# A change to a kernel

A Trainium2 kernel in raw Bass. Each change is traced through the code before it is run; then its result is given, and at the end why.

## The inputs

From the reference program:

~~~python
D_MODEL = 1024
BATCH = 1
SEQ = 512
DEPTH = 2
DEC_BATCH = 1
DEC_SEQ = 256
PAST_LEN = 128
GRID_W = 64
HEAD_DIM = 64
D_MIX = D_MODEL
A_HEADS = 4
A_DIM = A_HEADS * HEAD_DIM
A_LORA_W = 32
A_LORA_A = 32
A_LORA_G = 64
B_HEADS = 8
B_DIM = B_HEADS * HEAD_DIM
NA_KH_MAX = 8
NA_KW = 16
C_DIM = D_MIX - A_DIM - B_DIM
C_GROUPS = C_DIM // HEAD_DIM
HY_ORDER = 2
HY_BANDS = 16
HY_EMB = 1 + 2 * HY_BANDS
HY_FF = 64
HY_FAST_DECAY_PCT = 0.3
HY_SLOW_DECAY_PCT = 1.5
HY_TARGET = 1e-2
D_FF = 2816
NORM_EPS = 1e-5
GN_EPS = 64e-5
A_COLS = 3 * A_DIM + 2 * A_LORA_W + 2 * A_LORA_A + A_LORA_G
B_COLS = 3 * B_DIM
C_COLS = (HY_ORDER + 1) * C_DIM
N_PROJ = A_COLS + B_COLS + C_COLS
kernel_name = 'hybrid_bidir_rwkv7_natten2d_hyena_encoder'
~~~

The reference program's inputs, by name, type and shape:

~~~text
x_prompt: float32 [1, 512, 1024]
x_sample: float32 [1, 256, 1024]
norm_ffn1: float32 [2, 1024]
ffn1_w_in: float32 [2, 1024, 5632]
ffn1_w_out: float32 [2, 2816, 1024]
norm_mix: float32 [2, 1024]
w_in: float32 [2, 1024, 3264]
rwkv_mu: float32 [2, 960]
rwkv_w0: float32 [2, 2, 256]
rwkv_w_up: float32 [2, 2, 32, 256]
rwkv_a0: float32 [2, 2, 256]
rwkv_a_up: float32 [2, 2, 32, 256]
rwkv_g_up: float32 [2, 64, 256]
rwkv_k_k: float32 [2, 256]
rwkv_k_a: float32 [2, 256]
rwkv_r_k: float32 [2, 4, 64]
rwkv_ln_g: float32 [2, 256]
rwkv_ln_b: float32 [2, 256]
na_rpb: float32 [2, 8, 15, 31]
na_out_norm: float32 [2, 512]
hy_conv_w: float32 [2, 3, 768]
hy_conv_b: float32 [2, 768]
hy_ff_w1: float32 [2, 33, 64]
hy_ff_b1: float32 [2, 64]
hy_ff_w2: float32 [2, 64, 64]
hy_ff_b2: float32 [2, 64]
hy_ff_w3: float32 [2, 64, 1024]
hy_sin_freq: float32 [2, 64]
hy_bias: float32 [2, 2, 256]
hy_out_norm: float32 [2, 256]
w_out: float32 [2, 1024, 1024]
norm_ffn2: float32 [2, 1024]
ffn2_w_in: float32 [2, 1024, 5632]
ffn2_w_out: float32 [2, 2816, 1024]
final_norm: float32 [1024]
~~~

## The kernel

This version passes the check below. Parts that the changes do not touch are left out, as marked.

~~~python
from contextlib import ExitStack
import numpy as np
import concourse.bass as bass
# ... lines 4 to 9 stand in the diff
P = 128
LAYERS = 2
D = 1024
KT = D // P
SEQ, DEC = 512, 256
T = SEQ + DEC
SEGS = [(0, SEQ), (SEQ, DEC)]
HALF = T // 2
FF = 2816
FT = FF // P
# ... lines 20 to 22 left out
A_TILES, C_TILES, QK_TILES, V_TILES = 8, 6, 8, 4
PROJ_TILES = A_TILES + C_TILES + QK_TILES + V_TILES
OUT_TILES = D // P
FF_BLOCKS = [(0, 8), (8, 8), (16, 6)]
FF_USES = 2 * FT + len(FF_BLOCKS) * OUT_TILES
RAWS, SPLITS = 3, 4
USES = FF_USES + PROJ_TILES + OUT_TILES + FF_USES
CH = 64
CHUNKS = T // CH
HB = CHUNKS // 2
NORM_EPS, GN_EPS = 1e-5, 64e-5
DECAY_SCALE = -float(np.exp(-0.5))
# ... lines 35 to 43 left out
POFF = {}
# ... lines 45 to 49 left out
SOFF = {}
NSMALL = 0
for _name, _n in SCOLS:
    SOFF[_name] = NSMALL
# ... lines 54 to 56 left out
COFF = {}
# ... lines 58 to 64 left out
HWOFF = {"w1": 0, "w2": 64, "w3": 128, "skip": 1152}
# ... lines 66 to 73 left out
        self.sem, self.count, self.sent = sem, {k: i + 1 for i, k in enumerate(keys)}, 0
        assert len(self.count) == len(keys)
    def at(self, *key):
        return self.sem, self.count[key]
    def inc(self, *key):
        self.sent += 1
        assert self.count[key] == self.sent, (key, self.count[key], self.sent)
        return self.sem, 1
def build(nc, xT, wa, par_d, small_d, const_d, hy_d, hw_d, outT):
    with ExitStack() as ctx:
        def sem(name):
            return ctx.enter_context(nc.semaphore(name))
        ctx.enter_context(nc.sbuf_tensor("fence", [P, 212000], mybir.dt.uint8))
        class Region:
            def __init__(self, at, end):
                self.at, self.end = (at + 31) // 32 * 32, end
            def __call__(self, name, shape, dtype=F32):
                t = nc.alloc_sbuf_tensor_at(name, shape, dtype, offset=self.at)
                self.at += (4 * int(np.prod(shape[1:])) + 31) // 32 * 32
                assert self.at <= self.end, (name, self.at, self.end)
                return t
        LIMIT = 229368
        TILE = 4 * T
# ... lines 97 to 101 left out
        dpar = fix("dpar", [P, 20])
        eps = fix("eps", [P, 2])
        small = fix("small", [P, NSMALL])
# ... lines 105 to 107 left out
        Z_MIXED = Z_SPLIT + 2 * SPLITS * 4 * KT * P
# ... lines 109 to 123 left out
        rw = Region(Z_MIXED + 2 * TILE, LIMIT)
        kk = rw("kk", [P, 2, T])
        ksum = rw("ksum", [P, 2, T])
        vtok = rw("vtok", [P, 2, CHUNKS, CH])
        pa = rw("pa", [P, A_TILES, T])
        tmp_at = rw.at
        tmp = rw("tmp", [P, 4, T])
        rt = Region(tmp_at, rw.at)
# ... lines 132 to 140 stand in the diff
        query = rb("query", [P, 2, CHUNKS, CH])
# ... lines 142 to 151 stand in the diff
        qT = aft("qT", [P, 4, T])
        kT = aft("kT", [P, 4, T])
        vta = aft("vta", [P, 6, 512])
# ... lines 155 to 158 left out
        bias = na("bias", [P, 8, 16, 64])
# ... lines 160 to 187 left out
        ps = ctx.enter_context(nc.psum_tensor("ps", [P, 8, 512], F32))
# ... lines 189 to 196 left out
        s_mhi, s_m, s_fin = sem("mixed_high_ready"), sem("mixed_split_ready"), sem("final_ready")
        s_fo, s_xup = sem("out_product_ready"), sem("x_updated")
        s_pj, s_raw, s_mixd = sem("proj_ready"), sem("raw_copied"), sem("raw_mixed")
        s_qk, s_qkc = sem("qkv_ready"), sem("qkv_copied")
        s_vstep, s_astep = sem("vector_step"), sem("scalar_step")
        s_bp, s_bv = sem("bias_products"), sem("bias_placed")
        s_sc, s_sm, s_pr, s_pn = sem("scores_ready"), sem("scores_biased"), sem("exp_done"), sem("probs_normed")
# ... lines 204 to 209 stand in the diff
        def layer_keys(fn):
            return [(l,) + k for l in L for k in fn()]
        def k_rp():
            out = []
# ... lines 214 to 231 stand in the diff
        def k_rv():
            out = []
# ... lines 234 to 242 stand in the diff
            for i in range(2):
                out += [("rk", i), ("done", i)]
            return out
# ... lines 246 to 265 left out
        rp, ra_, rv = (Events(sem(n), layer_keys(k)) for n, k in
# ... lines 267 to 269 left out
        def prm(name, i=0, rows=P):
            c = POFF[name] + i
            return par[0:rows, c:c + 1]
        def cs(name, p0=0, p1=P):
            return cst[p0:p1, COFF[name]:COFF[name] + dict(CCOLS)[name]]
        def mask(m):
            o = COFF["masks"] + CH * m
            return cst[:, o:o + CH].unsqueeze(1).broadcast_to([P, HB, CH])
        def eye_b(n=HB):
            return cs("eye").unsqueeze(1).broadcast_to([P, n, CH])
        def bank(b, n=512):
            return ps[:, b, 0:n]
        def units(b):
            return ps[:, b, 0:HALF].rearrange("p (c t) -> p c t", t=CH)
        def wide_units(b):
            return ps[:, b:b + 2, 0:HALF].rearrange("p b (c a t) -> p b c a t", a=2, t=CH)
# ... lines 286 to 295 stand in the diff
            return tab[:, kt, 256 * (ft - 4):256 * (ft - 4) + 256:2]
        def chain(d, s):
            out = [(s if d == 0 else 7 - s, 0)]
# ... lines 299 to 301 left out
        def x_count(l, part):
            return 112 * l + {0: 0, 2: 48, 1: 64}[part]
# ... lines 304 to 339 left out
        def _(sp):
            sp.dma_start(x[:, :, :], xT).then_inc(s_x, 16)
            sp.dma_start(cst[:, :], const_d).then_inc(s_const, 16)
            def load_tile(n):
                if n >= RAWS:
                    sp.wait_ge(s_w, n - RAWS + 1)
                k = tile_k(n) * P
                sp.dma_start(wring[:, n % RAWS, :, :].rearrange("p k m -> p (k m)")[:, 0:k],
                             wa[n // USES, n % USES][:, 0:k]).then_inc(s_wa[n % RAWS], 16)
            for l in L:
                if l:
# ... lines 351 to 357 stand in the diff
                    flat = t[:, :, :].rearrange("p a b -> p (a b)") if len(t.shape) == 3 else t[:, :]
                    sp.dma_start(flat, hy_d[:, HOFF[n]:HOFF[n] + dict(HCOLS)[n]]).then_inc(s_hy, 16)
                sp.dma_start(altrow[:, :], hy_d[0:1, HOFF["altrow"]:HOFF["altrow"] + 512]).then_inc(s_hy, 16)
                sp.dma_start(hwt[:, :], hw_d[l]).then_inc(s_hy, 16)
                for u in range(FF_USES + PROJ_TILES + RAWS, USES):
                    load_tile(USES * l + u)
            sp.wait_ge(s_fin, 1)
            sp.dma_start(outT, hout[:, :, :]).then_inc(s_out, 16)
            sp.wait_ge(s_out, 16)
        @block.tensor
        def _(pe):
            norms = [0]
            gns = [0]
            def mm(out, lhsT, rhs, start=True, stop=True):
                return pe.matmul(out, lhsT, rhs, start=start, stop=stop)
# ... lines 373 to 424 left out
            def proj(l, i):
# ... lines 426 to 432 left out
                for s, (t0, tn) in enumerate(SEGS):
                    for c in range(KT):
                        if i in (0, A_TILES) and s == 0:
# ... lines 436 to 512 stand in the diff
                    pe.wait_ge(*rv.at(l, "ksq", i))
                    for s, (t0, tn) in enumerate(SEGS):
                        m = mm(bank(s, tn), blk, tmp[:, 1, t0:t0 + tn])
                    m.then_inc(*rp.inc(l, "ksq", i))
                    for f in range(2):
                        for c in range(HB):
                            for hd in range(2):
                                r = slice(64 * hd, 64 * hd + 64)
                                t0 = (f * HB + c) * CH
                                m = mm(ps[r, 2 + f, CH * c:CH * c + CH], pa[r, 4 + i, t0:t0 + CH], cs("eye")[r, :])
                    m.then_inc(*rp.inc(l, "vt", i))
# ... lines 524 to 541 stand in the diff
                            for c, col in chain(d, s - 1):
                                for hd in range(2):
# ... lines 544 to 546 left out
                        m.then_inc(*rp.inc(l, "chain", d, s))
                    pe.wait_ge(*rv.at(l, "state", d, 7))
# ... lines 549 to 555 stand in the diff
                            m = mm(units(2 + f), blk, half_cols(olocal, i, f))
                        m.then_inc(*rp.inc(l, "mean", d, i))
                        pe.wait_ge(*ra_.at(l, "osq", d, i))
                        for f in range(2):
                            m = mm(bank(4 + f, HALF), blk, tmp[:, 0, f * HALF:(f + 1) * HALF])
                        m.then_inc(*rp.inc(l, "var", d, i))
                for i in range(2):
                    pe.wait_ge(*rv.at(l, "rk", i))
                    for s, (t0, tn) in enumerate(SEGS):
                        mm(bank(s, tn), blk, tmp[:, 0, t0:t0 + tn])
                        lo = SOFF["g_up"] + P * i
# ... lines 567 to 574 left out
            def filters(l):
# ... lines 576 to 584 left out
                for p in range(6):
                    if p:
                        pe.wait_ge(*hv.at(l, "win", p - 1))
                    for dr in range(2):
                        lo = HWOFF["w3"] + 512 * dr
# ... lines 590 to 759 left out
        def _(sa):
# ... lines 761 to 786 left out
            def norm():
                for f in range(2):
                    sa.wait_ge(s_sum, 2 * norms[0] + f + 1)
                    A(rstd[:, f * HALF:(f + 1) * HALF], bank(6 + f, HALF), ACT.Sqrt,
                      bias=eps[:, 0:1], scale=1.0 / D).then_inc(s_root, 1)
# ... lines 792 to 814 left out
            def copy_raw(l, i, bufs, cap):
                pi = 14 * l + i
                split_to(min(use_base(l, 1) + i + 2, cap))
                for s, (t0, tn) in enumerate(SEGS):
                    sa.wait_ge(s_pj, 2 * pi + s + 1)
# ... lines 820 to 825 stand in the diff
                    for s, (t0, tn) in enumerate(SEGS):
                        m = A(tmp[:, 2, t0:t0 + tn], bank(s, tn), ACT.Sqrt, scale=float(HD))
                    m.then_inc(*ra_.inc(l, "kroot", i))
# ... lines 829 to 854 stand in the diff
                            .then_inc(*ra_.inc(l, "osq", d, i))
                        sa.wait_ge(*rp.at(l, "var", d, i))
                        for f in range(2):
                            m = A(tmp[:, 1, f * HALF:(f + 1) * HALF], bank(4 + f, HALF), ACT.Sqrt, bias=eps[:, 1:2])
                        m.then_inc(*ra_.inc(l, "oroot", d, i))
# ... lines 860 to 880 left out
            def qkv(l, cap):
                for i in range(QK_TILES):
                    split_to(min(use_base(l, 1) + A_TILES + C_TILES + i + 2, cap))
                    sa.wait_ge(s_qk, 14 * l + i + 1)
                    dst = qT if i < 4 else kT
# ... lines 886 to 892 left out
            def attention(l):
                def exps(u):
                    kn = 512 if u % 6 < 4 else 256
                    sa.wait_ge(s_sm, 48 * l + u + 1)
                    b = u % SCB
                    A(sc[:, b, 0:kn], sc[:, b, 0:kn], ACT.Exp, bias=nmax[:, b:b + 1],
                      accum_out=ssum[:, b:b + 1]).then_inc(s_pr, 1)
                def turned(u):
                    hd, i = u // 6, u % 6
# ... lines 902 to 977 left out
        def _(ve):
# ... lines 979 to 981 left out
            TT, TS, STT = ve.tensor_tensor, ve.tensor_scalar, ve.scalar_tensor_tensor
            M, AD, SU = ALU.mult, ALU.add, ALU.subtract
            def step(ins):
                steps[0] += 1
                ins.then_inc(s_vstep, 1)
                ve.wait_ge(s_vstep, steps[0])
# ... lines 988 to 1086 left out
            def flat(t):
                return t.rearrange("p c t -> p (c t)")
            def batch(l, d, i, s, f):
                k, o = (l, "b", d, i), 4 * f
# ... lines 1091 to 1151 stand in the diff
                    TT(tmp[:, 1, :], tmp[:, 0, :], tmp[:, 0, :], M).then_inc(*rv.inc(l, "ksq", i))
                    ve.wait_ge(*rp.at(l, "vt", i))
                    for f in range(2):
                        m = ve.tensor_copy(half_cols(vtok, i, f), units(2 + f))
                    m.then_inc(*rv.inc(l, "vt", i))
                    ve.wait_ge(*ra_.at(l, "kroot", i))
                    step(TS(tmp[:, 2, :], tmp[:, 2, :], 1e-12, None, ALU.max))
                    step(ve.reciprocal(tmp[:, 2, :], tmp[:, 2, :]))
# ... lines 1160 to 1195 stand in the diff
                            for c, col in chain(d, 0):
                                ve.memset(state[:, :, c, :], 0.0)
                        else:
                            ve.wait_ge(*rp.at(l, "chain", d, s))
                        prev = chain(d, s - 1)
                        for c, col in chain(d, s):
# ... lines 1202 to 1204 left out
                            else:
                                got = ps[:, 0, 0:256].rearrange("p (i q t) -> p i q t", i=2, q=2)[:, :, col, :]
                                de = pc[:, :, pcol].unsqueeze(2).broadcast_to([P, 2, CH])
                                step(TT(state[:, :, c, :], got, de, M))
                                m = TT(state[:, :, c, :], state[:, :, c, :], inject[:, :, pcol, :], AD)
# ... lines 1210 to 1215 stand in the diff
                        ve.wait_ge(*rp.at(l, "mean", d, i))
                        ve.wait_ge(*rv.at(l, "oread", d, i))
                        for f in range(2):
                            m = TT(half_cols(olocal, i, f), half_cols(olocal, i, f), units(2 + f), SU)
                        m.then_inc(*rv.inc(l, "ocen", d, i))
                        ve.wait_ge(*ra_.at(l, "oroot", d, i))
# ... lines 1222 to 1388 left out
            for l in L:
# ... lines 1390 to 1398 left out
                split_h("norm_mix")
                zero_pads(raw)
                for i in range(A_TILES):
# ... lines 1402 to 1407 stand in the diff
                    conv_mix(l, i, cap_b)
                for i in range(QK_TILES):
# ... lines 1410 to 1424 left out
def constants():
    c = np.zeros((P, NCONST), np.float32)
    p = np.arange(P)
    row, col = (p % CH)[:, None], np.arange(CH)[None, :]
# ... lines 1429 to 1433 left out
    low, up, same = col < row, col > row, col // 16 == row // 16
# ... lines 1435 to 1458 left out
    for s, (t0, tn) in enumerate(SEGS):
# ... lines 1460 to 1477 left out
    wa, par, small, hw = [], [], [], []
# ... lines 1479 to 1510 left out
    out.update(wa=np.stack(wa), par=np.stack(par), small=np.stack(small),
               const=constants(), hyc=hyena_constants(), hyw=np.stack(hw))
# ... lines 1513 to 1519 left out
    args.append(nc.dram_tensor("outT", (P, KT, T), F32, kind="ExternalOutput").ap())
# ... lines 1521 to 1524 left out
~~~

## The check

Each version is built for the chip and then run in the instruction-level simulator with its race detector on. The run must end, and the outputs must be finite and agree with the reference within bounds. A version can fail by a data race, a semaphore race, a deadlock, NaN or inf, wrong values, a read of memory that it has not written, or a refusal by the build. The simulator fills memory that was never written with NaN and refuses most reads of bytes that still belong to an earlier tile.

## Change 1, to the kernel above

~~~diff
--- before.py
+++ after.py
@@ -4,6 +4,7 @@
 from concourse import mybir
 F32 = mybir.dt.float32
 F32R = mybir.dt.float32r
+BF16 = mybir.dt.bfloat16
 ACT = mybir.ActivationFunctionType
 ALU = mybir.AluOpType
 AX = mybir.AxisListType
@@ -132,9 +133,14 @@
         raw = [rt(f"raw{i}", [P, T + 3]) for i in range(2)]
         nbr = rt("nbr", [P, T + 1])
         ar = rw("ar", [P, CHUNKS, 2, CH])
-        beta = rw("beta", [P, CHUNKS, CH])
-        kap = rw("kap", [P, CHUNKS, CH])
-        scanm = rw("scanm", [P, T + 1])
+        vbd = rw("values_bd", [P, CHUNKS, 2, CH])
+        btok_bd = rw("btok_bd", [P, CHUNKS, 2, CH])
+        Q1_ = rw("Q1", [P, HB, 2, CH])
+        beta_bd = btok_bd
+        xs = Region(16544, 16544 + KT * TILE)
+        Na_bd, Ma_bd, No_bd, G_bd = [xs(n + "_bd", [P, CHUNKS, 2, CH]) for n in ["Na", "Ma", "No", "G"]]
+        Lak_bd = Nb_bd = X_bd = G_bd
+        Q0_bd = Na_bd
         rb = Region(Z, Z_MIXED)
         trans = rb("trans", [P, 2, CHUNKS, CH])
         inject = rb("inject", [P, 2, CHUNKS, CH])
@@ -142,10 +148,18 @@
         olocal = rb("olocal", [P, 2, CHUNKS, CH])
         state = rb("state", [P, 2, CHUNKS, CH])
         pc = rb("pc", [P, 2, CHUNKS])
-        narrow = ["No", "Lak", "Mrb", "Mrk", "Na", "Nb", "Ma", "Mb", "X", "btok", "ktok"]
-        No, Lak, Mrb, Mrk, Na, Nb, Ma, Mb, X, btok, ktok = [
-            [rb(f"{n}{f}", [P, HB, CH]) for f in range(2)] for n in narrow]
-        R, Q = [[rb(f"{n}{f}", [P, HB, 2, CH]) for f in range(2)] for n in ["R", "Q"]]
+        rb.at = (rb.at + 31) // 32 * 32
+        scanm = nc.alloc_sbuf_tensor_at("scanm", [P, T + 1], BF16, offset=rb.at)
+        rb.at += 2 * T + 32
+        ktok_bd = rb("ktok_bd", [P, CHUNKS, 2, CH])
+        kap_bd = ktok_bd
+        Mb_bd = rb("Mb_bd", [P, CHUNKS, 2, CH])
+        alpha_bd = Q1_bd = Mb_bd
+        Na, Ma, No, Mrb, btok, Mrk, X, Nb, Mb = [
+            rb(n, [P, CHUNKS, CH]) for n in ["Na", "Ma", "No", "Mrb", "btok", "Mrk", "X", "Nb", "Mb"]]
+        beta, kap = Nb, Mb
+        R = rb("R", [P, CHUNKS, 2, CH])
+        Q = [rb("Q0", [P, HB, 2, CH]), Q1_]
         aft = Region(Z_AFTER, LIMIT)
         conv = aft("conv", [P, C_TILES, T])
         q_at = aft.at
@@ -204,6 +218,7 @@
         s_tr, s_tc, s_pv, s_pvc = sem("probs_turned"), sem("turned_copied"), sem("attn_out"), sem("attn_out_copied")
         s_g1, s_g2, s_g3, s_g4 = sem("gnorm_squares"), sem("gnorm_sums"), sem("gnorm_root"), sem("gnorm_done")
         s_zero, s_eps, s_out = sem("pads_zeroed"), sem("eps_set"), sem("stored")
+        s_spill, s_back = sem("x_spilled"), sem("x_back")
         L = range(LAYERS)
         DI = [(d, i) for d in range(2) for i in range(2)]
         BATCH = 11
@@ -214,18 +229,31 @@
             for i in range(2):
                 out += [("ksq", i), ("vt", i)]
             for d in range(2):
+                out += [("lora", d, 0)]
                 for i in range(2):
-                    out += [("lora", d, i)] + [("b", d, i, s, f) for s in range(BATCH) for f in range(2)]
+                    for s in range(BATCH):
+                        for f in range(2):
+                            out += [("b", d, i, s, f)]
+                            if (i, s, f) == (0, 7, 1):
+                                out += [("lora", d, 1)]
                 out += [("chain", d, s) for s in range(2, 8)]
                 for i in range(2):
                     out += [("read", d, i), ("mean", d, i), ("var", d, i)]
             return out + [("bonus", i) for i in range(2)]
         def k_ra():
             out = [("kroot", i) for i in range(2)] + [("tanh",)]
+            exps = lambda d, i: [(n, d, i) for n in ("expE", "expL", "expN")]
             for d in range(2):
+                out += [("sig", d, 0)] + exps(d, 0)
                 for i in range(2):
-                    out += [("sig", d, i), ("expE", d, i), ("expL", d, i), ("expN", d, i)]
-                    out += [("copy", d, i, s, f) for s in range(2) for f in range(2)]
+                    out += [("bdf", d, i)]
+                    for s in range(BATCH):
+                        for f in range(2):
+                            out += [("b", d, i, s, f)]
+                            if (i, s, f) == (0, 8, 0):
+                                out += [("sig", d, 1)]
+                            if (i, s, f) == (0, 9, 1):
+                                out += exps(d, 1)
                 for i in range(2):
                     out += [("osq", d, i), ("oroot", d, i)]
             return out
@@ -234,9 +262,18 @@
             for i in range(2):
                 out += [("ksq", i), ("vt", i), ("kk", i)]
             for d in range(2):
+                out += [("cum", d, 0), ("keys", d, 0)]
                 for i in range(2):
-                    out += [("cum", d, i), ("feat", d, i)]
-                    out += [("b", d, i, s, f) for s in range(BATCH) for f in range(2)]
+                    out += [("alpha", d, i), ("beta", d, i), ("feat", d, i)]
+                    for s in range(BATCH):
+                        for f in range(2):
+                            if s in (5, 9):
+                                out += [("first", d, i, s, f)]
+                            out += [("b", d, i, s, f)]
+                            if (i, s, f) == (0, 8, 1):
+                                out += [("cum", d, 1)]
+                            if (i, s, f) == (0, 9, 1):
+                                out += [("keys", d, 1)]
                 out += [("state", d, s) for s in range(1, 8)]
                 for i in range(2):
                     out += [("oread", d, i), ("ocen", d, i), ("onorm", d, i)]
@@ -286,10 +323,9 @@
         def mask3(m):
             o = COFF["masks"] + CH * m
             return cst[:, o:o + CH].unsqueeze(1).unsqueeze(1).broadcast_to([P, 2, HB // 2, CH])
-        def split3(t):
-            return t[:, :, :].rearrange("p (b c) t -> p b c t", b=2)
         def half_cols(t, i, f):
             return t[:, i, f * HB:(f + 1) * HB, :]
+        BLOCKS = [(slice(0, CH), 0), (slice(CH, P), 1)]
         def table(tab, kt, ft):
             if ft < 4:
                 return tab[:, kt, P * ft:P * ft + P]
@@ -351,7 +387,16 @@
                     sp.wait_ge(s_h, 8 * 4 * l)
                 sp.dma_start(par[:, :], par_d[l]).then_inc(s_par, 16)
                 sp.dma_start(small[:, :], small_d[l]).then_inc(s_par, 16)
-                for u in range(FF_USES + PROJ_TILES + RAWS):
+                for u in range(FF_USES + 3):
+                    load_tile(USES * l + u)
+                sp.wait_ge(s_xup, x_count(l, 0) + 48)
+                sp.dma_start(outT, x[:, :, :]).then_inc(s_spill, 16)
+                for u in range(FF_USES + 3, FF_USES + A_TILES + RAWS):
+                    load_tile(USES * l + u)
+                sp.wait_ge(s_spill, 16 * (l + 1))
+                sp.wait_ge(*rv.at(l, "b", 1, 1, BATCH - 1, 1))
+                sp.dma_start(x[:, :, :], outT).then_inc(s_back, 16)
+                for u in range(FF_USES + A_TILES + RAWS, FF_USES + PROJ_TILES + RAWS):
                     load_tile(USES * l + u)
                 sp.wait_ge(s_g4, 6 * l + 4)
                 for t, n in ((hcos, "cos"), (hsin, "sin"), (hdecay, "decay"), (hz, "z")):
@@ -436,77 +481,76 @@
                             pe.wait_ge(s_h, hbase + c + 1)
                         m = mm3(bank(2 * (pi % 2) + s, tn), w_k(w, c), h_k(c, slice(t0, t0 + tn)), c == 0, c == KT - 1)
                     m.then_inc(s_pj, 1)
-            def both(b, lhs, rhs, start=True, stop=True):
+            def both(b, lhs, rhs, lhs2=None, rhs2=None):
                 for c in range(HB):
-                    for hd in range(2):
-                        r = slice(64 * hd, 64 * hd + 64)
-                        m = mm(ps[r, b, CH * c:CH * c + CH], lhs(r, c), rhs(r, c), start, stop)
-                return m
-            def pair(b, lhs, rhs, lhs2, rhs2):
-                for c in range(HB):
-                    for hd in range(2):
-                        r = slice(64 * hd, 64 * hd + 64)
-                        o = ps[r, b, CH * c:CH * c + CH]
-                        mm(o, lhs(r, c), rhs(r, c), True, False)
-                        m = mm(o, lhs2(r, c), rhs2(r, c), False, True)
+                    o = ps[:, b, CH * c:CH * c + CH]
+                    m = mm(o, lhs(c), rhs(c), True, lhs2 is None)
+                    if lhs2:
+                        m = mm(o, lhs2(c), rhs2(c), False, True)
                 return m
             def wide(b, lhs, rhs):
                 for c in range(HB):
-                    for hd in range(2):
-                        r = slice(64 * hd, 64 * hd + 64)
-                        m = mm(ps[r, b + c // 3, P * (c % 3):P * (c % 3) + P], lhs(r, c),
-                               rhs(r, c).rearrange("p a t -> p (a t)"))
+                    m = mm(ps[:, b + c // 3, P * (c % 3):P * (c % 3) + P], lhs(c), rhs(c).rearrange("p a t -> p (a t)"))
                 return m
             def batch(l, d, i, s, f):
                 c0, o = f * HB, 4 * f
-                al = lambda r, c: ar[r, c0 + c, 0, :]
-                arr = lambda r, c: ar[r, c0 + c, :, :]
-                be = lambda r, c: beta[r, c0 + c, :]
-                ka = lambda r, c: kap[r, c0 + c, :]
-                vv = lambda r, c: vtok[r, i, c0 + c, :]
-                ey = lambda r, c: cs("eye")[r, :]
-                B = lambda t: (lambda r, c: t[f][r, c, :])
-                W = lambda t, a: (lambda r, c: t[f][r, c, a, :])
-                WW = lambda t: (lambda r, c: t[f][r, c, :, :])
+                D = lambda t: (lambda c: t[:, c0 + c, :, :].rearrange("p a t -> p (a t)"))
+                B = lambda t: (lambda c: t[:, c0 + c, :])
+                arr = lambda c: ar[:, c0 + c, :, :]
+                vv = lambda c: vtok[:, i, c0 + c, :]
+                RR = lambda c: R[:, c0 + c, :, :]
+                QQ = lambda c: Q[f][:, c, :, :]
+                Q1 = lambda c: Q[f][:, c, 1, :]
+                ey = lambda c: cs("eye")
                 if s:
                     pe.wait_ge(*rv.at(l, "b", d, i, s - 1, f))
+                    pe.wait_ge(*ra_.at(l, "b", d, i, s - 1, f))
                 if s == 0:
-                    both(o, al, be)
-                    wide(o + 1, be, arr)
-                    m = both(o + 3, be, ey)
+                    both(o, D(alpha_bd), B(beta))
+                    wide(o + 1, D(beta_bd), arr)
+                    m = both(o + 3, D(beta_bd), ey)
                 elif s == 1:
-                    wide(o, ka, arr)
-                    both(o + 2, ka, ey)
-                    m = both(o + 3, al, ey)
+                    wide(o, D(kap_bd), arr)
+                    both(o + 2, D(kap_bd), ey)
+                    m = both(o + 3, D(alpha_bd), ey)
                 elif s == 2:
-                    both(o, B(Lak), vv)
-                    both(o + 1, B(Ma), B(Na))
-                    m = both(o + 2, B(Na), B(Ma))
+                    both(o + 1, D(Ma_bd), B(Na))
+                    both(o + 2, D(Na_bd), B(Ma))
+                    m = both(o, D(Lak_bd), vv)
                 elif s == 3:
-                    both(o, B(Nb), B(X))
-                    both(o + 1, B(Mb), B(Nb))
-                    m = both(o + 2, B(Nb), B(Mb))
+                    both(o + 1, D(Mb_bd), B(Nb))
+                    both(o + 2, D(Nb_bd), B(Mb))
+                    m = both(o, D(Nb_bd), B(X))
                 elif s == 4:
-                    both(o, B(Na), B(X))
-                    m = both(o + 1, B(Ma), B(Na))
+                    both(o + 1, D(Ma_bd), B(Na))
+                    m = both(o, D(Na_bd), B(X))
                 elif s == 5:
-                    m = both(o, B(Nb), B(X))
+                    m = both(o, D(Nb_bd), B(X))
                 elif s == 6:
-                    both(o, B(No), B(X))
-                    both(o + 1, B(X), B(No))
-                    m = wide(o + 2, B(X), WW(R))
+                    both(o, D(No_bd), B(X))
+                    both(o + 1, D(X_bd), B(No))
+                    m = wide(o + 2, D(X_bd), RR)
                 elif s == 7:
-                    m = both(o, B(Na), B(Ma))
+                    m = both(o, D(Na_bd), B(Ma))
                 elif s == 8:
-                    m = wide(o, B(Mb), WW(Q))
+                    if (i, f) == (0, 1):
+                        pe.wait_ge(*ra_.at(l, "sig", d, 1))
+                    m = wide(o, D(Mb_bd), QQ)
                 elif s == 9:
-                    m = wide(o + 2, B(Ma), WW(R))
+                    m = wide(o + 2, D(Ma_bd), RR)
                 else:
-                    both(o, W(Q, 0), B(btok))
-                    pair(o + 1, B(btok), W(Q, 1), B(ktok), vv)
-                    both(o + 2, W(Q, 0), B(Mrb))
-                    m = pair(o + 3, W(Q, 1), B(Mrb), vv, B(Mrk))
+                    both(o, D(Q0_bd), B(btok))
+                    both(o + 1, D(btok_bd), Q1, D(ktok_bd), vv)
+                    both(o + 2, D(Q0_bd), B(Mrb))
+                    m = both(o + 3, D(Q1_bd), B(Mrb), D(vbd), B(Mrk))
                 m.then_inc(*rp.inc(l, "b", d, i, s, f))
+            def lora(l, d, i):
+                wr, arow = slice(32 * d, 32 * d + 32), slice(64 + 32 * d, 96 + 32 * d)
+                lo = SOFF["lora"] + P * i
+                mm(bank(5), small[wr, lo:lo + P], pa[wr, 6, 0:SEQ])
+                mm(bank(6), small[arow, lo:lo + P], pa[arow, 6, 0:SEQ])
+                mm(ps[:, 7, 0:DEC], small[wr, lo:lo + P], pa[wr, 6, SEQ:T])
+                mm(ps[:, 7, DEC:2 * DEC], small[arow, lo:lo + P], pa[arow, 6, SEQ:T]).then_inc(*rp.inc(l, "lora", d, i))
             def rwkv(l):
                 blk = cs("blk")
                 for i in range(2):
@@ -524,18 +568,20 @@
                     pe.wait_ge(*rv.at(l, "kk", i))
                 pe.wait_ge(*ra_.at(l, "tanh"))
                 for d in range(2):
+                    if d:
+                        pe.wait_ge(*ra_.at(l, "oroot", 0, 1))
+                    lora(l, d, 0)
                     for i in range(2):
-                        for s, (t0, tn) in enumerate(SEGS):
-                            wr, arow = slice(32 * d, 32 * d + 32), slice(64 + 32 * d, 96 + 32 * d)
-                            lo = SOFF["lora"] + P * i
-                            mm(bank(s, tn), small[wr, lo:lo + P], pa[wr, 6, t0:t0 + tn])
-                            m = mm(bank(2 + s, tn), small[arow, lo:lo + P], pa[arow, 6, t0:t0 + tn])
-                        m.then_inc(*rp.inc(l, "lora", d, i))
                         pe.wait_ge(*rv.at(l, "feat", d, i))
+                        pe.wait_ge(*ra_.at(l, "bdf", d, i))
                         for s in range(BATCH):
                             for f in range(2):
                                 batch(l, d, i, s, f)
-                        pe.wait_ge(*rv.at(l, "b", d, i, BATCH - 1, 1))
+                                if (i, s, f) == (0, 7, 1):
+                                    lora(l, d, 1)
+                        for f in range(2):
+                            pe.wait_ge(*rv.at(l, "b", d, i, BATCH - 1, f))
+                            pe.wait_ge(*ra_.at(l, "b", d, i, BATCH - 1, f))
                     for s in range(2, 8):
                         pe.wait_ge(*rv.at(l, "state", d, s - 1))
                         for i in range(2):
@@ -549,7 +595,10 @@
                     for i in range(2):
                         for f in range(2):
                             c0 = f * HB
-                            m = both(f, lambda r, c: state[r, i, c0 + c, :], lambda r, c: query[r, i, c0 + c, :])
+                            for c in range(HB):
+                                for hd in range(2):
+                                    r = slice(64 * hd, 64 * hd + 64)
+                                    m = mm(ps[r, f, CH * c:CH * c + CH], state[r, i, c0 + c, :], query[r, i, c0 + c, :])
                         m.then_inc(*rp.inc(l, "read", d, i))
                         pe.wait_ge(*rv.at(l, "oread", d, i))
                         for f in range(2):
@@ -820,6 +869,65 @@
                     if pi >= 2 and s == 0:
                         sa.wait_ge(s_mixd, pi - 1)
                     sa.copy(bufs[pi % 2][:, 1 + t0 + s:1 + t0 + s + tn], bank(2 * (pi % 2) + s, tn)).then_inc(s_raw, 1)
+            def sigmoids(l, d, i):
+                sa.wait_ge(*rp.at(l, "lora", d, i))
+                if i:
+                    sa.wait_ge(*rv.at(l, "feat", d, 0))
+                w0, a0 = prm("rwkv_w0", 2 * d + i), prm("rwkv_a0", 2 * d + i)
+                A(tmp[:, 0, 0:SEQ], bank(5), ACT.Sigmoid, bias=w0)
+                A(tmp[:, 1, 0:SEQ], bank(6), ACT.Sigmoid, bias=a0)
+                A(tmp[:, 0, SEQ:T], ps[:, 7, 0:DEC], ACT.Sigmoid, bias=w0)
+                A(tmp[:, 1, SEQ:T], ps[:, 7, DEC:2 * DEC], ACT.Sigmoid, bias=a0).then_inc(*ra_.inc(l, "sig", d, i))
+            def exps(l, d, i):
+                sa.wait_ge(*rv.at(l, "cum", d, i))
+                A(tmp[:, 0, :], tmp[:, 0, :], ACT.Exp).then_inc(*ra_.inc(l, "expE", d, i))
+                A(tmp[:, 3, :], tmp[:, 2, :], ACT.Exp).then_inc(*ra_.inc(l, "expL", d, i))
+                A(tmp[:, 2, :], tmp[:, 2, :], ACT.Exp, scale=-1.0).then_inc(*ra_.inc(l, "expN", d, i))
+            def batch(l, d, i, s, f):
+                k, o = (l, "b", d, i), 4 * f
+                h = slice(f * HB, (f + 1) * HB)
+                def diagonal(dst, src, blocks=BLOCKS):
+                    for r, a in blocks:
+                        m = sa.copy(dst[r, h, a, :], src[r, :, :])
+                    return m
+                def minus(dst, b):
+                    return A(dst, units(b), ACT.Copy, scale=-1.0)
+                if s == 1:
+                    sa.wait_ge(*rv.at(*k, 0, f))
+                    diagonal(Na_bd, Na[:, h, :])
+                    diagonal(Ma_bd, Ma[:, h, :])
+                elif s == 5:
+                    diagonal(No_bd, No[:, h, :])
+                sa.wait_ge(*rp.at(*k, s, f))
+                if s == 0:
+                    sa.copy(btok[:, h, :], units(o + 3))
+                    m = diagonal(btok_bd, units(o + 3))
+                elif s == 1:
+                    diagonal(ktok_bd, units(o + 2))
+                    m = minus(R[:, h, 0, :], o + 3)
+                elif s == 2:
+                    diagonal(Nb_bd, units(o + 1))
+                    m = minus(R[:, h, 1, :], o)
+                elif s == 3:
+                    m = diagonal(Na_bd, units(o + 1))
+                elif s == 4:
+                    m = diagonal(Nb_bd, units(o + 1))
+                elif s == 5:
+                    sa.wait_ge(*rv.at(l, "first", d, i, 5, f))
+                    m = diagonal(X_bd, X[:, h, :], BLOCKS[1:])
+                elif s == 6:
+                    for b in range(2):
+                        m = sa.copy(Q[f][:, 3 * b:3 * b + 3, :, :].rearrange("p c a t -> p (c a t)"), bank(o + 2 + b, HALF))
+                elif s == 7:
+                    m = diagonal(Mb_bd, units(o), BLOCKS[1:])
+                elif s == 8:
+                    m = diagonal(Ma_bd, Ma[:, h, :])
+                elif s == 9:
+                    sa.wait_ge(*rv.at(l, "first", d, i, 9, f))
+                    m = diagonal(Q1_bd, Q[f][:, :, 1, :])
+                else:
+                    m = sa.copy(half_cols(olocal, i, f), units(o + 3))
+                m.then_inc(*ra_.inc(*k, s, f))
             def rwkv(l):
                 for i in range(2):
                     sa.wait_ge(*rp.at(l, "ksq", i))
@@ -829,26 +937,30 @@
                 A(pa[0:64, 7, :], pa[0:64, 7, :], ACT.Sigmoid)
                 A(pa[0:64, 6, :], pa[0:64, 6, :], ACT.Tanh).then_inc(*ra_.inc(l, "tanh"))
                 for d in range(2):
+                    if d:
+                        sa.wait_ge(*rv.at(l, "onorm", 0, 1))
+                    sigmoids(l, d, 0)
+                    exps(l, d, 0)
                     for i in range(2):
-                        sa.wait_ge(*rp.at(l, "lora", d, i))
-                        if (d, i) != (0, 0):
-                            dd, ii = DI[DI.index((d, i)) - 1]
-                            sa.wait_ge(*rv.at(l, "feat", dd, ii))
-                        if d == 1 and i == 0:
-                            sa.wait_ge(*rv.at(l, "onorm", 0, 1))
-                        for s, (t0, tn) in enumerate(SEGS):
-                            A(tmp[:, 0, t0:t0 + tn], bank(s, tn), ACT.Sigmoid, bias=prm("rwkv_w0", 2 * d + i))
-                            m = A(tmp[:, 1, t0:t0 + tn], bank(2 + s, tn), ACT.Sigmoid, bias=prm("rwkv_a0", 2 * d + i))
-                        m.then_inc(*ra_.inc(l, "sig", d, i))
-                        sa.wait_ge(*rv.at(l, "cum", d, i))
-                        A(tmp[:, 0, :], tmp[:, 0, :], ACT.Exp).then_inc(*ra_.inc(l, "expE", d, i))
-                        A(tmp[:, 3, :], tmp[:, 2, :], ACT.Exp).then_inc(*ra_.inc(l, "expL", d, i))
-                        A(tmp[:, 2, :], tmp[:, 2, :], ACT.Exp, scale=-1.0).then_inc(*ra_.inc(l, "expN", d, i))
-                        for s in range(2):
+                        if (d, i) == (0, 0):
+                            sa.wait_ge(*rv.at(l, "kk", 1))
+                            sa.wait_ge(*rv.at(l, "alpha", d, i))
+                        for r, a in BLOCKS:
+                            sa.copy(vbd[r, :, a, :], vtok[r, i, :, :])
+                        sa.wait_ge(*rv.at(l, "alpha", d, i))
+                        for r, a in BLOCKS:
+                            sa.copy(alpha_bd[r, :, a, :], ar[r, :, 0, :])
+                        sa.wait_ge(*rv.at(l, "beta", d, i))
+                        for r, a in BLOCKS:
+                            m = sa.copy(beta_bd[r, :, a, :], beta[r, :, :])
+                        m.then_inc(*ra_.inc(l, "bdf", d, i))
+                        for s in range(BATCH):
                             for f in range(2):
-                                sa.wait_ge(*rp.at(l, "b", d, i, s, f))
-                                dst, b = ((btok, 3), (ktok, 2))[s]
-                                sa.copy(dst[f][:, :, :], units(4 * f + b)).then_inc(*ra_.inc(l, "copy", d, i, s, f))
+                                batch(l, d, i, s, f)
+                                if (i, s, f) == (0, 8, 0):
+                                    sigmoids(l, d, 1)
+                                if (i, s, f) == (0, 9, 1):
+                                    exps(l, d, 1)
                     for i in range(2):
                         sa.wait_ge(*rv.at(l, "ocen", d, i))
                         A(tmp[:, 0, :], olocal[:, i, :, :].rearrange("p c t -> p (c t)"), ACT.Square)\
@@ -1091,61 +1203,101 @@
                 masks = ((LOW_D, LOW_O, LOW_S, LOW_I), (UP_D, UP_O, UP_S, UP_I))
                 low, up = masks if d == 0 else masks[::-1]
                 cp = ve.tensor_copy
-                w6 = lambda t, b: t[f][:, 3 * b:3 * b + 3, :, :].rearrange("p c a t -> p (c a t)")
+                h = slice(f * HB, (f + 1) * HB)
+                half = lambda t: t[:, h, :].rearrange("p (b c) t -> p b c t", b=2)
+                q3 = lambda a: Q[f][:, :, a, :].rearrange("p (b c) t -> p b c t", b=2)
+                r3 = lambda a: R[:, h, a, :].rearrange("p (b c) t -> p b c t", b=2)
+                def diagonal(dst, src, blocks=BLOCKS):
+                    for r, a in blocks:
+                        m = cp(dst[r, h, a, :], src[r, :, :])
+                    return m
                 ve.wait_ge(*rp.at(*k, s, f))
                 if s:
                     ve.wait_ge(*rv.at(*k, s - 1, f))
                 if s == 0:
-                    TT(Na[f][:, :, :], units(o), mask(low[0]), M)
-                    TT(No[f][:, :, :], units(o), mask(low[1]), M)
+                    TT(Na[:, h, :], units(o), mask(low[0]), M)
                     w1 = wide_units(o + 1)
-                    TT(split3(Ma[f]), w1[:, :, :, 0, :], mask3(up[0]), M)
-                    ve.wait_ge(*ra_.at(l, "copy", d, i, 0, f))
-                    m = TT(split3(Mrb[f]), w1[:, :, :, 1, :], mask3(up[3]), M)
+                    TT(half(Ma), w1[:, :, :, 0, :], mask3(up[0]), M)
+                    TT(No[:, h, :], units(o), mask(low[1]), M)
+                    m = TT(half(Mrb), w1[:, :, :, 1, :], mask3(up[3]), M)
                 elif s == 1:
                     w3 = wide_units(o)
-                    TT(X[f][:, :, :], Ma[f][:, :, :], eye_b(), AD)
-                    TT(split3(Lak[f]), w3[:, :, :, 0, :], mask3(up[2]), M)
-                    TT(split3(Mrk[f]), w3[:, :, :, 1, :], mask3(up[3]), M)
-                    ve.wait_ge(*ra_.at(l, "copy", d, i, 1, f))
-                    m = TS(R[f][:, :, 0, :], units(o + 3), -1.0, None, M)
+                    for r, a in BLOCKS:
+                        dst = Lak_bd[r, h, a, :].rearrange("p (b c) t -> p b c t", b=2)
+                        TT(dst, w3[r, :, :, 0, :], mask3(up[2])[r], M)
+                    TT(X[:, h, :], Ma[:, h, :], eye_b(), AD)
+                    m = TT(half(Mrk), w3[:, :, :, 1, :], mask3(up[3]), M)
                 elif s == 2:
-                    TS(R[f][:, :, 1, :], units(o), -1.0, None, M)
-                    cp(Nb[f][:, :, :], units(o + 1))
-                    m = cp(Mb[f][:, :, :], units(o + 2))
+                    diagonal(Mb_bd, units(o + 2))
+                    cp(Nb[:, h, :], units(o + 1))
+                    m = cp(Mb[:, h, :], units(o + 2))
                 elif s == 3:
-                    TT(X[f][:, :, :], X[f][:, :, :], units(o), AD)
-                    cp(Na[f][:, :, :], units(o + 1))
-                    m = cp(Ma[f][:, :, :], units(o + 2))
+                    diagonal(Ma_bd, units(o + 2))
+                    cp(Na[:, h, :], units(o + 1))
+                    m = TT(X[:, h, :], X[:, h, :], units(o), AD)
                 elif s == 4:
-                    TT(X[f][:, :, :], X[f][:, :, :], units(o), AD)
-                    m = cp(Nb[f][:, :, :], units(o + 1))
+                    m = TT(X[:, h, :], X[:, h, :], units(o), AD)
                 elif s == 5:
-                    m = TT(X[f][:, :, :], X[f][:, :, :], units(o), AD)
+                    TT(X[:, h, :], X[:, h, :], units(o), AD).then_inc(*rv.inc(l, "first", d, i, s, f))
+                    ve.wait_ge(*rv.at(l, "first", d, i, s, f))
+                    m = diagonal(X_bd, X[:, h, :], BLOCKS[:1])
                 elif s == 6:
-                    cp(Ma[f][:, :, :], units(o))
-                    cp(Na[f][:, :, :], units(o + 1))
-                    for b in range(2):
-                        m = cp(w6(Q, b), bank(o + 2 + b, HALF))
+                    diagonal(Na_bd, units(o + 1))
+                    m = cp(Ma[:, h, :], units(o))
                 elif s == 7:
-                    m = cp(Mb[f][:, :, :], units(o))
+                    m = diagonal(Mb_bd, units(o), BLOCKS[:1])
                 elif s == 8:
-                    for b in range(2):
-                        m = TT(w6(R, b), w6(Q, b), bank(o + b, HALF), AD)
+                    w = wide_units(o)
+                    for a in range(2):
+                        m = TT(r3(a), q3(a), w[:, :, :, a, :], AD)
                 elif s == 9:
-                    for b in range(2):
-                        m = TT(w6(Q, b), w6(R, b), bank(o + 2 + b, HALF), AD)
+                    w = wide_units(o + 2)
+                    TT(q3(1), r3(1), w[:, :, :, 1, :], AD).then_inc(*rv.inc(l, "first", d, i, s, f))
+                    for r, a in BLOCKS:
+                        dst = Q0_bd[r, h, a, :].rearrange("p (b c) t -> p b c t", b=2)
+                        m = TT(dst, r3(0)[r], w[r, :, :, 0, :], AD)
                 else:
                     TT(half_cols(trans, i, f), units(o), eye_b(), AD)
-                    decay_end = pc[:, i, f * HB:(f + 1) * HB].unsqueeze(2).broadcast_to([P, HB, CH])
+                    decay_end = pc[:, i, h].unsqueeze(2).broadcast_to([P, HB, CH])
                     TT(half_cols(inject, i, f), units(o + 1), decay_end, M)
-                    TT(half_cols(query, i, f), units(o + 2), ar[:, f * HB:(f + 1) * HB, 1, :], AD)
-                    m = cp(half_cols(olocal, i, f), units(o + 3))
+                    m = TT(half_cols(query, i, f), units(o + 2), ar[:, h, 1, :], AD)
                 m.then_inc(*rv.inc(*k, s, f))
+            def cumulate(l, d, i):
+                ve.wait_ge(*ra_.at(l, "sig", d, i))
+                step(TS(tmp[:, 0, :], tmp[:, 0, :], DECAY_SCALE, None, M))
+                if d == 0:
+                    step(ve.tensor_tensor_scan(tmp[:, 2, :], scanm[:, 0:T], tmp[:, 0, :], 0.0, M, AD))
+                else:
+                    step(ve.tensor_tensor_scan(tmp[:, 2, ::-1], scanm[:, T:0:-1], tmp[:, 0, ::-1], 0.0, M, AD))
+                TT(tmp[:, 0, :], tmp[:, 2, :], tmp[:, 0, :], SU).then_inc(*rv.inc(l, "cum", d, i))
+            def keys(l, d, i):
+                kf, bf, k_in = flat(kap[:, :, :]), flat(beta[:, :, :]), pa[:, 2 + i, :]
+                step(TS(kf, tmp[:, 1, :], prm("rwkv_k_a", i), dpar[:, 16 + i:17 + i], M, AD))
+                step(TT(kf, kf, k_in, M))
+                if d == 0:
+                    ve.tensor_copy(ksum[:, i, :], kf)
+                else:
+                    TT(ksum[:, i, :], ksum[:, i, :], kf, AD)
+                TT(bf, kk[:, i, :], tmp[:, 1, :], M).then_inc(*rv.inc(l, "keys", d, i))
+            def features(l, d, i):
+                v3 = lambda t: t.rearrange("p (c t) -> p c t", t=CH)
+                ve.wait_ge(*rv.at(l, "keys", d, i))
+                ve.wait_ge(*ra_.at(l, "expE", d, i))
+                TT(ar[:, :, 0, :], v3(kk[:, i, :]), v3(tmp[:, 0, :]), M).then_inc(*rv.inc(l, "alpha", d, i))
+                ve.wait_ge(*ra_.at(l, "expN", d, i))
+                TT(beta[:, :, :], beta[:, :, :], v3(tmp[:, 2, :]), M).then_inc(*rv.inc(l, "beta", d, i))
+                ve.wait_ge(*ra_.at(l, "expL", d, i))
+                TT(ar[:, :, 1, :], v3(pa[:, i, :]), v3(tmp[:, 3, :]), M)
+                ve.tensor_copy(pc[:, i, :], v3(tmp[:, 3, :])[:, :, CH - 1 if d == 0 else 0])
+                for r, a in BLOCKS:
+                    m = TT(kap_bd[r, :, a, :], kap[r, :, :], v3(tmp[:, 2, :])[r], M)
+                m.then_inc(*rv.inc(l, "feat", d, i))
             def rwkv(l):
-                c2 = lambda t, n: t[:, n, :]
                 step(ve.memset(scanm[:, :], 1.0))
-                m = ve.memset(scanm[:, 0:T + 1:CH], 0.0)
+                step(ve.memset(scanm[:, 0:T + 1:CH], 0.0))
+                ve.wait_ge(s_spill, 16 * (l + 1))
+                for t in (Na_bd, Ma_bd, No_bd, G_bd, vbd, btok_bd, ktok_bd, Mb_bd):
+                    m = ve.memset(t[:, :, :, :].rearrange("p c a t -> p (c a t)"), 0.0)
                 step(m)
                 for i in range(2):
                     step(TS(tmp[:, 0, :], pa[:, 2 + i, :], prm("rwkv_k_k", i), None, M))
@@ -1160,36 +1312,20 @@
                     TT(kk[:, i, :], tmp[:, 0, :], tmp[:, 2, :], M).then_inc(*rv.inc(l, "kk", i))
                     ve.wait_ge(*rv.at(l, "kk", i))
                 for d in range(2):
+                    cumulate(l, d, 0)
+                    keys(l, d, 0)
                     for i in range(2):
-                        ve.wait_ge(*ra_.at(l, "sig", d, i))
-                        step(TS(tmp[:, 0, :], tmp[:, 0, :], DECAY_SCALE, None, M))
-                        if d == 0:
-                            step(ve.tensor_tensor_scan(tmp[:, 2, :], scanm[:, 0:T], tmp[:, 0, :], 0.0, M, AD))
-                        else:
-                            step(ve.tensor_tensor_scan(tmp[:, 2, ::-1], scanm[:, T:0:-1], tmp[:, 0, ::-1], 0.0, M, AD))
-                        TT(tmp[:, 0, :], tmp[:, 2, :], tmp[:, 0, :], SU).then_inc(*rv.inc(l, "cum", d, i))
-                        step(TS(kap[:, :, :].rearrange("p c t -> p (c t)"), tmp[:, 1, :], prm("rwkv_k_a", i),
-                                dpar[:, 16 + i:17 + i], M, AD))
-                        kf, bf, k_in = flat(kap[:, :, :]), flat(beta[:, :, :]), pa[:, 2 + i, :]
-                        step(TT(kf, kf, k_in, M))
-                        if d == 0:
-                            ve.tensor_copy(ksum[:, i, :], kf)
-                        else:
-                            TT(ksum[:, i, :], ksum[:, i, :], kf, AD)
-                        step(TT(bf, kk[:, i, :], tmp[:, 1, :], M))
-                        v3 = lambda t: t.rearrange("p (c t) -> p c t", t=CH)
-                        ve.wait_ge(*ra_.at(l, "expE", d, i))
-                        TT(ar[:, :, 0, :], v3(kk[:, i, :]), v3(tmp[:, 0, :]), M)
-                        ve.wait_ge(*ra_.at(l, "expL", d, i))
-                        TT(ar[:, :, 1, :], v3(pa[:, i, :]), v3(tmp[:, 3, :]), M)
-                        ve.tensor_copy(pc[:, i, :], v3(tmp[:, 3, :])[:, :, CH - 1 if d == 0 else 0])
-                        ve.wait_ge(*ra_.at(l, "expN", d, i))
-                        TT(bf, bf, tmp[:, 2, :], M)
-                        TT(kf, kf, tmp[:, 2, :], M).then_inc(*rv.inc(l, "feat", d, i))
+                        if i:
+                            ve.wait_ge(*rv.at(l, "b", d, 0, BATCH - 1, 1))
+                        features(l, d, i)
                         ve.wait_ge(*rv.at(l, "feat", d, i))
                         for s in range(BATCH):
                             for f in range(2):
                                 batch(l, d, i, s, f)
+                                if (i, s, f) == (0, 8, 1):
+                                    cumulate(l, d, 1)
+                                if (i, s, f) == (0, 9, 1):
+                                    keys(l, d, 1)
                     ve.wait_ge(*rv.at(l, "b", d, 1, BATCH - 1, 1))
                     for s in range(1, 8):
                         if s == 1:
@@ -1210,6 +1346,7 @@
                         m.then_inc(*rv.inc(l, "state", d, s))
                     for i in range(2):
                         ve.wait_ge(*rp.at(l, "read", d, i))
+                        ve.wait_ge(*ra_.at(l, "b", d, i, BATCH - 1, 1))
                         for f in range(2):
                             m = TT(half_cols(olocal, i, f), half_cols(olocal, i, f), units(f), AD)
                         m.then_inc(*rv.inc(l, "oread", d, i))
@@ -1402,6 +1539,7 @@
                     shift_mix(l, i, cap_a)
                 rwkv(l)
                 split_to(use_base(l, 1) + A_TILES)
+                ve.wait_ge(s_back, 16 * (l + 1))
                 split_h("norm_mix")
                 zero_pads(hraw)
                 for i in range(C_TILES):
~~~

### Trace

1. Hunks in order.
   - `BF16` is added.
   - SBUF: `beta`/`kap`/fp32 `scanm` leave `rw`; `vbd`, `btok_bd`, `Q1_` enter. `xs` at 16544 holds `Na_bd`, `Ma_bd`, `No_bd`, `G_bd`. The `rb` tiles are rebuilt with bf16 `scanm`, `ktok_bd`, `Mb_bd` and aliases.
   - Semaphores `s_spill`, `s_back`; new key orders for `rp`, `ra_`, `rv`.
   - `split3` goes, `BLOCKS` comes. SP spills `x` to `outT` and reloads it.
   - PE: block-diagonal 128-row products; `lora` on banks 5, 6, 7.
   - ACT: `sigmoids`, `exps`, `batch`. DVE: `batch`, `cumulate`, `keys`, `features`, zeroing memsets, a wait for `olocal`, a wait on `s_back`.

2. Space. Each `[P,12,2,64]` fp32 tile takes 6144 B; four make 24576 = `KT * TILE`, so `xs` is exactly full. In `rb`, five tiles take 30720 and `pc` 96. `scanm` takes 1538 B of its 1568 reserved. Then 12288 + 27648 + 6144 + 3072 follow: 81536 in all, against 76896 before. `Z` and `Z_SPLIT` are left out, so the end cannot be formed; likewise for `rw`, which grows by 6112 B. The address of `x` is also unprinted; 16544 is taken as its start.

3. Could the spill store an unfinished `x`, or the memsets run early? SP waits `x_count(l, 0) + 48`: 48 in layer 0, 160 in layer 1, the count after the first feed-forward. DVE runs `ve.wait_ge(s_spill, 16 * (l + 1))` before zeroing, and 16 is one full DMA. The hazard is closed there.

4. Could the reload overwrite live `_bd` tiles? SP waits `rv` `b 1 1 10 1`. DVE reaches that increment after `rp` step 10, whose matmuls are the last readers of `Q0_bd`. ACT's last write in `xs` is `Ma_bd` at step 8, and PE waited for it before step 9. The reload also waits `s_spill`, so the DRAM read follows the write. DVE waits `s_back` before `split_h`. In layer 1 the count is 32 and DVE zeroes the tiles again.

5. Does SP's new wait starve the weight ring? Before it SP loads through `FF_USES + A_TILES + 2`, whose wait is `s_w >= FF_USES + A_TILES` in layer 0. If the last split were left until after `rwkv`, DVE's `split_to(use_base(l, 1) + A_TILES)` still precedes its `s_back` wait. No printed cycle forms. The bodies of `split_to` and `cap_a` are left out.

6. Key orders. PE increments `lora d 0`, batches, and after (0,7,1) `lora d 1`: as `k_rp`. ACT: `sig`, three exps, `bdf`, then `b`, with `sig d 1` after (0,8,0) and exps after (0,9,1): as `k_ra`. DVE: `cum`, `keys`, `alpha`, `beta`, `feat`, then `first` before `b` at 5 and 9, `cum` after (0,8,1), `keys` after (0,9,1): as `k_rv`. The asserts hold.

7. Could the early lora cycle or collide? After batch (0,7,1), PE writes banks 5, 6, 7. Step 6 for f=1 used 4–7, and PE waited for both readers before step 7, which writes only bank 4. PE issues (8,0) on banks 0, 1, then waits `sig d 1` at (8,1). ACT needs only (8,0) and `lora d 1` to give it. DVE's `cumulate` then follows, and ACT's exps wait `cum`. The chain is acyclic. For d=1, `lora(l, 1, 0)` waits `oroot 0 1`, after ACT's read of banks 4 and 5.

8. `tmp` under overlap: `sigmoids(d,1)` writes planes 0 and 1 after `feat d 0`, when `features` has read planes 0, 2, 3 and `keys` plane 1. For d=1, i=0, ACT waits `onorm 0 1`. These accesses are ordered.

9. Aliases, first trip. `beta_bd` is read at step 0; ACT puts `btok` there after `rp` 0. `kap_bd` is read at step 1; ACT puts `ktok` there after `rp` 1. `alpha_bd` is read at 0 and 1; DVE writes `Mb_bd` after `rp` 2. `G_bd` goes `Lak` (read at 2), `Nb` from step 2 (read at 3), `Nb` from step 4 (read at 5), `X` from step 5 (read at 6). Each overwrite sits behind the `rp` of its last reader. Only diagonal blocks are rewritten, so the zeros survive.

10. Later trips. DVE writes `Na_bd` at 6 after its step-4 reader, and `Q0_bd` there after `rp` 9. ACT writes `Q1_bd` over `Mb_bd` after `rp` 9, its last reader being step 8. `keys(d,1)` writes `beta`/`kap` over `Nb`/`Mb` after (0,9,1); their last PE read was step 3. For i=1, `features` waits `b d 0 10 1` before touching `ar` and `ktok_bd`; ACT itself waited `rp` 10 before rewriting `vbd`, `alpha_bd` and `beta_bd`.

11. Values. Step 3 no longer writes `Ma`, but step 4 uses `Ma_bd`, written from bank o+2. Step 4 no longer writes `Nb`, but step 5 uses `Nb_bd`. Step 6 writes `Ma` again; ACT copies it at 8 for step 9. `first` orders X before ACT's lower block at 5 and Q's second half at 9. The algebra matches the old narrow products.

12. PSUM banks shared by ACT and DVE. Step 7 reads bank o on partitions 0–63 by DVE and 64–127 by ACT: different quadrants. At step 2, however, ACT runs `diagonal(Nb_bd, units(o + 1))` while DVE runs `diagonal(Mb_bd, units(o + 2))` twice and then `cp(Nb[:, h, :], units(o + 1))`. Step 3 repeats this with `Na`. No semaphore orders these reads. The Trainium skill's PSUM page says simultaneous reads by two engines in one bank and quadrant collide on silicon. The engines start on different banks: ACT's two o+1 copies come first while DVE handles o+2, so overlap is possible, not certain. No value changes in memory. Whether the detector counts two reads is not settled by any printed line. This stays open as the main risk.

13. `olocal` moves to ACT at step 10. DVE waits `ra_` `b d i 10 1` before adding to it, and for d=1 ACT is behind `onorm 0 1`. PE waits both engines for both f before reusing banks.

14. The memsets of `ktok_bd`, `Mb_bd` and `scanm` land in space shared with `h`. ACT copies the last A projection only after `s_pj`; the `shift_mix` body that consumes it is left out, but must follow the raw copy to have data.

15. Operands. Products use 128 rows, at most 128 columns, and wide banks take 3 × 128 = 384 fp32. GpSimd is not given PSUM. VectorE instructions have one PSUM tensor input each. Scan takes a bf16 multiplier (0 and 1 exact) with fp32 output. ACT's Copy with scale −1 replaces a multiply.

16. Weighing: orders, aliases and waits close; the two-engine bank reads of steps 2 and 3 are the one possible fault, a B. The riskiest new access is the `x` reload, closed by the wait on `b 1 1 10 1`. The forecast is a pass, with some doubt from step 12 and from unseen space totals.

Verdict before the run: it passes the check (chance of passing: 69 in 100).

### Result

The version failed with a data race.

~~~text
PsumBankConflict: PSUM bank conflict (core 0): PE WRITE(ps) and the earlier PE WRITE(ps) both use PSUM bank 7, partitions 0-31, and nothing orders them: the earlier instruction is PE instruction #3611 and engine PE is only synchronized with PE instructions through #3608. PSUM collision: two Tensor Engine matmuls from different row tiles (stationary operands at SBUF partitions 0 and 64, tiling mode 32x128) write the same PSUM bank quadrant (partitions 0-127 and 0-127) without ordering. The PE array runs different row tiles of one tiling mode concurrently; on trn2 this is NRT error 1004 (PSUM_COLLISION) at 4 or more fp32 columns per matmul and silently wrong sums at 1-2 columns.
Prior Instruction I-4711 :  PE Matmult out=[dt.float32@ps_set+3584:[[4096, 128], [1, 256]]] in=[dt.float32@pa_73_set+5120:[[6144, 32], [1, 256]], dt.float32@small_55_set:[[632, 32], [1, 128]]] start_tensor_calc=True stop_tensor_calc=True tile_size=(32, 128) tile_position=(0, 0) 
Current Instruction I-4712 :  PE Matmult out=[dt.float32@ps_set+3840:[[4096, 128], [1, 256]]] in=[dt.float32@pa_73_set+398336:[[6144, 32], [1, 256]], dt.float32@small_55_set+40448:[[632, 32], [1, 128]]] start_tensor_calc=True stop_tensor_calc=True tile_size=(32, 128) tile_position=(64, 0)  update:S[rwkv_products]++1
~~~

## Trying a fix

The message names PE instructions I-4711 and I-4712, the last two products of `lora`. I-4711 takes `small[wr, ...]` from partition 0 and writes bank 7, columns 0-255 (`ps` byte 3584 as printed). I-4712 takes `small[arow, ...]` from partition 64 and writes columns 256-511 (3840). These are different row tiles of mode 32x128, with no wait between them, so they may run together; disjoint columns do not help. The new line writing `ps[:, 7, DEC:2 * DEC]` sets it off: formerly each product had its own bank. The repair needs a fourth bank free at every `lora`. Bank 4 still holds step 7 of f=1; bank 3 was drained after step 6 and is next written at step 9, behind `sig`. A kindred slip is that ACT and DVE read bank o+1 unordered at steps 2 and 3; DVE must wait there.

~~~diff
--- before.py
+++ after.py
@@ -551,5 +551,5 @@
                 mm(bank(6), small[arow, lo:lo + P], pa[arow, 6, 0:SEQ])
                 mm(ps[:, 7, 0:DEC], small[wr, lo:lo + P], pa[wr, 6, SEQ:T])
-                mm(ps[:, 7, DEC:2 * DEC], small[arow, lo:lo + P], pa[arow, 6, SEQ:T]).then_inc(*rp.inc(l, "lora", d, i))
+                mm(ps[:, 3, 0:DEC], small[arow, lo:lo + P], pa[arow, 6, SEQ:T]).then_inc(*rp.inc(l, "lora", d, i))
             def rwkv(l):
                 blk = cs("blk")
@@ -878,5 +878,5 @@
                 A(tmp[:, 1, 0:SEQ], bank(6), ACT.Sigmoid, bias=a0)
                 A(tmp[:, 0, SEQ:T], ps[:, 7, 0:DEC], ACT.Sigmoid, bias=w0)
-                A(tmp[:, 1, SEQ:T], ps[:, 7, DEC:2 * DEC], ACT.Sigmoid, bias=a0).then_inc(*ra_.inc(l, "sig", d, i))
+                A(tmp[:, 1, SEQ:T], ps[:, 3, 0:DEC], ACT.Sigmoid, bias=a0).then_inc(*ra_.inc(l, "sig", d, i))
             def exps(l, d, i):
                 sa.wait_ge(*rv.at(l, "cum", d, i))
@@ -1230,8 +1230,10 @@
                 elif s == 2:
                     diagonal(Mb_bd, units(o + 2))
+                    ve.wait_ge(*ra_.at(*k, s, f))
                     cp(Nb[:, h, :], units(o + 1))
                     m = cp(Mb[:, h, :], units(o + 2))
                 elif s == 3:
                     diagonal(Ma_bd, units(o + 2))
+                    ve.wait_ge(*ra_.at(*k, s, f))
                     cp(Na[:, h, :], units(o + 1))
                     m = TT(X[:, h, :], X[:, h, :], units(o), AD)
~~~

Each `lora` product now has its own bank. Before `lora(l, 0, 0)` bank 3 was read ahead of `kk`; before `lora(l, 1, 0)`, ahead of `osq`. Its next writer follows `feat` or `sig`. The two DVE waits need only ACT's same step, which needs only `rp` and earlier steps, so no cycle forms, and no event count changes. The stop came early in the mixer, so a later fault or wrong values may still be hidden; a pass is likely. Chance of passing: 80 in 100.

The patched version passed the check.

The pass confirms that `lora` with its fourth product in bank 3 is clean. The patch cures the fault, though the patched version was not run on a chip. The cause's "byte 3584 as printed" is wrong: 3584 is an element offset, 7 × 512. "The repair needs a fourth bank" is too strict: a wait on the third product's completion before the fourth would also have ordered the two writes in bank 7. The two DVE waits, which no run tested alone, hold DVE's o+1 copy and the DVE instructions after it until ACT's same step is done; at step 2 that includes ACT's bank-o read.

## Why change 1 failed

The deciding rule stands in the message and on the Trainium skill's PSUM page: different row tiles of one tiling mode must not write one bank and quadrant at the same time, and software must order them. The passing kernel used `bank(s, tn)` for `wr` and `bank(2 + s, tn)` for `arow`, so the two row tiles never shared a bank. The fault is real on the chip: the page measured error 1004 at 4 or more columns.

The trace in hindsight. Step 7 went wrong. It wrote "PE writes banks 5, 6, 7" and checked those banks only against earlier readers, never the four `lora` products against each other. The slices `wr` and `arow`, with `[:, 7, 0:DEC]` and `[:, 7, DEC:2 * DEC]`, showed two row tiles in one bank. Step 15's "Products use 128 rows" is false for `lora`, which uses 32, and hid the tiling. Its "at most 128 columns" is false there too: the `lora` products write 512 or 256 columns. Step 16 then wrongly called the two-engine reads "the one possible fault" and forecast a pass.

Step 12 found a second hazard: ACT and DVE both read bank o+1 at steps 2 and 3. Its "No value changes in memory" misses the point. The PSUM page says simultaneous reads by ScalarE and VectorE of one bank and quadrant raise the error and mostly return wrong data. The patched version orders the pair: DVE waits for ACT's step before its `Nb` and `Na` copies. No run shows whether the checker would have flagged it.

To carry over. When products with fewer than 128 contraction rows are packed into one PSUM bank, compare the start partitions of their stationary operands. Different row tiles of one tiling mode that write the same quadrants of one bank need separate banks, or a wait on the first product's completion or an explicit drain between them, even on one PE queue and in disjoint columns.
